# FFN-norm transposes: new PSUM bank layout, coarser semaphores between PE, ACT and DVE, and start-up ordering on the Vector queue

A Trainium2 kernel in raw Bass, reviewed for correctness before it was run.

## The reference

~~~python
import math
import jax, jax.numpy as jnp
from jax import lax
import numpy as np
D_MODEL = 1024
BATCH = 1
SEQ = 128
DEPTH = 4
DEC_BATCH = 1
DEC_SEQ = 256
PAST_LEN = 128
GRID_W = 64
N_MIXERS = 3
N_A = (DEPTH + 2) // 3
N_B = (DEPTH + 1) // 3
N_C = DEPTH // 3
N_MOD = 9
D_FF = ((8 * D_MODEL // 3 + 127) // 128) * 128
EPS = 1e-6
H_A = D_MODEL // 128
DK_A = 128
DV_A = 128
INNER_A = H_A * DV_A
CONV_K = 5
CHUNK = 64
H_B = D_MODEL // 128
DH_B = 64
Q_BLOCK = 128
ROPE_BASE = 10000.0
POOL_WINDOWS = (2, 4, 8, 16)
POOL_GW = D_MODEL // 4
kernel_name = 'hybrid_diffusion_prefix_trunk_step'
F32 = jnp.float32
def _rms(x, g):
    xf = x.astype(F32)
    y = xf * lax.rsqrt(jnp.mean(xf * xf, axis=-1, keepdims=True) + EPS) * g.astype(F32)
    return y.astype(x.dtype)
def _l2(x):
    xf = x.astype(F32)
    return xf * lax.rsqrt(jnp.sum(xf * xf, axis=-1, keepdims=True) + EPS)
def _modulation(cond, w, b):
    m = jax.nn.silu(cond) @ w + b
    return m.reshape(cond.shape[0], 1, N_MOD, D_MODEL)
def _adanorm(x, g, shift, scale):
    return _rms(x, g) * (1.0 + scale) + shift
def _half_ffn(x, m, j0, g, wg, wu, wd):
    h = _adanorm(x, g, m[:, :, j0], m[:, :, j0 + 1])
    f = (jax.nn.silu(h @ wg) * (h @ wu)) @ wd
    return x + 0.5 * m[:, :, j0 + 2] * f
def _dwconv_centred(x, w):
    k, ch = w.shape
    return lax.conv_general_dilated(x, w[:, None, :].astype(x.dtype), window_strides=(1,),
                                    padding=[(k // 2, k // 2)],
                                    dimension_numbers=('NWC', 'WIO', 'NWC'),
                                    feature_group_count=ch)
def _chunk_gated_delta(q, k, v, g, beta, s0):
    b, l, h, dk = q.shape
    dv = v.shape[-1]
    n = l // CHUNK
    ch = lambda t: t.reshape(b, n, CHUNK, h, t.shape[-1]).transpose(1, 0, 3, 2, 4)
    cg = lambda t: t.reshape(b, n, CHUNK, h).transpose(1, 0, 3, 2)
    q, k, v = ch(q) * (dk ** -0.5), ch(k), ch(v)
    gcum = jnp.cumsum(cg(g), axis=-1)
    beta = cg(beta)
    idx = jnp.arange(CHUNK)
    incl = idx[:, None] >= idx[None, :]
    strict = idx[:, None] > idx[None, :]
    diff = gcum[..., :, None] - gcum[..., None, :]
    decay = jnp.where(incl, jnp.exp(jnp.where(incl, diff, 0.0)), 0.0)
    kb = k * beta[..., None]
    lmat = jnp.where(strict, jnp.einsum('nbhid,nbhjd->nbhij', kb, k) * decay, 0.0)
    amat = lmat + jnp.eye(CHUNK, dtype=F32)
    rhs = jnp.concatenate([v * beta[..., None], kb * jnp.exp(gcum)[..., None]], axis=-1)
    sol = lax.linalg.triangular_solve(amat, rhs, left_side=True, lower=True, unit_diagonal=True)
    u, w = sol[..., :dv], sol[..., dv:]
    attn = jnp.einsum('nbhid,nbhjd->nbhij', q, k) * decay
    qg = q * jnp.exp(gcum)[..., None]
    kd = k * jnp.exp(gcum[..., -1:] - gcum)[..., None]
    glast = jnp.exp(gcum[..., -1])
    def step(s, xs):
        u_i, w_i, attn_i, qg_i, kd_i, gl_i = xs
        v_new = u_i - jnp.einsum('bhcd,bhde->bhce', w_i, s)
        o = jnp.einsum('bhcd,bhde->bhce', qg_i, s) + jnp.einsum('bhij,bhje->bhie', attn_i, v_new)
        s = s * gl_i[..., None, None] + jnp.einsum('bhcd,bhce->bhde', kd_i, v_new)
        return s, o
    s_fin, o = lax.scan(step, s0, (u, w, attn, qg, kd, glast))
    o = o.transpose(1, 0, 3, 2, 4).reshape(b, l, h, dv)
    return o, s_fin
def _gated_deltanet(h, w_in, conv_w, a_log, dt_bias, norm_g, w_out, s0_f, s0_b):
    b, l, _ = h.shape
    proj = h @ w_in
    qkv = jax.nn.silu(_dwconv_centred(proj[..., :3 * INNER_A], conv_w))
    z = proj[..., 3 * INNER_A:4 * INNER_A].reshape(b, l, H_A, DV_A)
    ab = proj[..., 4 * INNER_A:].astype(F32).reshape(b, l, 2, 2, H_A)
    q = _l2(qkv[..., :INNER_A].reshape(b, l, H_A, DK_A))
    k = _l2(qkv[..., INNER_A:2 * INNER_A].reshape(b, l, H_A, DK_A))
    v = qkv[..., 2 * INNER_A:].astype(F32).reshape(b, l, H_A, DV_A)
    g = -jnp.exp(a_log.astype(F32)) * jax.nn.softplus(ab[:, :, :, 0] + dt_bias.astype(F32))
    beta = jax.nn.sigmoid(ab[:, :, :, 1])
    o_f, s_f = _chunk_gated_delta(q, k, v, g[:, :, 0], beta[:, :, 0], s0_f.astype(F32))
    rev = lambda t: jnp.flip(t, axis=1)
    o_b, s_b = _chunk_gated_delta(rev(q), rev(k), rev(v), rev(g[:, :, 1]), rev(beta[:, :, 1]),
                                  s0_b.astype(F32))
    o = o_f + rev(o_b)
    o = _rms(o, norm_g) * jax.nn.silu(z.astype(F32))
    y = o.reshape(b, l, INNER_A).astype(h.dtype) @ w_out
    return y, s_f, s_b
def _rope_1d(x, pos):
    nf = x.shape[-1] // 2
    inv = ROPE_BASE ** (-jnp.arange(nf, dtype=F32) / nf)
    ang = pos.astype(F32)[:, None] * inv
    cos = jnp.cos(ang)[None, :, None, None, :]
    sin = jnp.sin(ang)[None, :, None, None, :]
    xf = x.astype(F32)
    x1, x2 = xf[..., :nf], xf[..., nf:]
    return jnp.concatenate([x1 * cos - x2 * sin, x2 * cos + x1 * sin], axis=-1).astype(x.dtype)
def _axial_rope(x, row, col):
    half = x.shape[-1] // 2
    return jnp.concatenate([_rope_1d(x[..., :half], row), _rope_1d(x[..., half:], col)], axis=-1)
def _diff_qkv(h, w_qkv):
    b, l, _ = h.shape
    qkv = (h @ w_qkv).reshape(b, l, 3, H_B, 2, DH_B)
    return qkv[:, :, 0], qkv[:, :, 1], qkv[:, :, 2].reshape(b, l, H_B, 2 * DH_B)
def _diff_lambda(lam_p, lam_init):
    lp = lam_p.astype(F32)
    return jnp.exp(jnp.sum(lp[0] * lp[1])) - jnp.exp(jnp.sum(lp[2] * lp[3])) + lam_init
def _diff_attend(q, k, v, lam, lam_init, norm_g, w_out):
    b, lq = q.shape[:2]
    nb = lq // Q_BLOCK
    qb = jnp.moveaxis(q.reshape(b, nb, Q_BLOCK, H_B, 2, DH_B), 1, 0)
    scale = DH_B ** -0.5
    def blk(qi):
        s = jnp.einsum('bqhcd,bkhcd->bhcqk', qi, k).astype(F32) * scale
        p = jax.nn.softmax(s, axis=-1)
        a = (p[:, :, 0] - lam * p[:, :, 1]).astype(v.dtype)
        return jnp.einsum('bhqk,bkhe->bqhe', a, v)
    o = lax.map(blk, qb)
    o = jnp.moveaxis(o, 0, 1).reshape(b, lq, H_B, 2 * DH_B)
    o = _rms(o, norm_g) * (1.0 - lam_init)
    return o.reshape(b, lq, H_B * 2 * DH_B) @ w_out
def _pool_mixer(h, w_pool, scale):
    b, l, d = h.shape
    hf = h.astype(F32)
    cs = jnp.concatenate([jnp.zeros((b, 1, d), F32), jnp.cumsum(hf, axis=1)], axis=1)
    t = jnp.arange(l)
    parts = []
    for gi, win in enumerate(POOL_WINDOWS):
        sl = slice(gi * POOL_GW, (gi + 1) * POOL_GW)
        lo = jnp.clip(t - win // 2, 0, l)
        hi = jnp.clip(t + win // 2, 0, l)
        cnt = (hi - lo).astype(F32)[None, :, None]
        csg = cs[:, :, sl]
        parts.append((csg[:, hi] - csg[:, lo]) / cnt - hf[:, :, sl])
    dlt = jnp.stack(parts, axis=2)
    y = jnp.einsum('blgc,gce->blge', dlt, w_pool.astype(F32)).reshape(b, l, d) * scale.astype(F32)
    return y.astype(h.dtype)
def setup_inputs(seed: int = 0) -> dict:
    key = jax.random.key(seed)
    ks = iter(jax.random.split(key, 40))
    D = D_MODEL
    def nrm(shape, s=1.0):
        return jax.random.normal(next(ks), shape, F32) * s
    inp = {}
    inp['x_prompt'] = nrm((BATCH, SEQ, D))
    inp['x_sample'] = nrm((DEC_BATCH, DEC_SEQ, D))
    inp['state_a'] = nrm((DEC_BATCH, N_A, 2, H_A, DK_A, DV_A), 0.1)
    inp['cache_k'] = nrm((DEC_BATCH, N_B, PAST_LEN, H_B, 2 * DH_B))
    inp['cache_v'] = nrm((DEC_BATCH, N_B, PAST_LEN, H_B, 2 * DH_B))
    inp['c'] = nrm((DEC_BATCH, D))
    inp['c_ctx'] = nrm((D,))
    inp['w_mod'] = nrm((DEPTH, D, N_MOD * D), 0.5 * D ** -0.5)
    inp['b_mod'] = nrm((DEPTH, N_MOD * D), 0.01)
    inp['norm_g'] = 1.0 + nrm((DEPTH, 3, D), 0.02)
    inp['ffn_wg'] = nrm((DEPTH, 2, D, D_FF), D ** -0.5)
    inp['ffn_wu'] = nrm((DEPTH, 2, D, D_FF), D ** -0.5)
    inp['ffn_wd'] = nrm((DEPTH, 2, D_FF, D), D_FF ** -0.5)
    inp['a_w_in'] = nrm((N_A, D, 4 * INNER_A + 4 * H_A), D ** -0.5)
    inp['a_conv'] = nrm((N_A, CONV_K, 3 * INNER_A), CONV_K ** -0.5)
    a_val = jax.random.uniform(next(ks), (N_A, 2, H_A), F32, minval=1.0, maxval=16.0)
    inp['a_A_log'] = jnp.log(a_val)
    dt = jnp.exp(jax.random.uniform(next(ks), (N_A, 2, H_A), F32,
                                    minval=math.log(1e-3), maxval=math.log(1e-1)))
    inp['a_dt_bias'] = dt + jnp.log(-jnp.expm1(-dt))
    inp['a_norm_g'] = 1.0 + nrm((N_A, DV_A), 0.02)
    inp['a_w_out'] = nrm((N_A, INNER_A, D), INNER_A ** -0.5)
    inp['b_w_qkv'] = nrm((N_B, D, 3 * H_B * 2 * DH_B), D ** -0.5)
    inp['b_lam'] = nrm((N_B, 4, DH_B), 0.1)
    inp['b_norm_g'] = 1.0 + nrm((N_B, 2 * DH_B), 0.02)
    inp['b_w_out'] = nrm((N_B, H_B * 2 * DH_B, D), (H_B * 2 * DH_B) ** -0.5)
    inp['c_w_pool'] = nrm((N_C, 4, POOL_GW, POOL_GW), POOL_GW ** -0.5)
    inp['c_scale'] = 1.0 + nrm((N_C, D), 0.02)
    inp['final_g'] = 1.0 + nrm((D,), 0.02)
    return inp
def reference(x_prompt, x_sample, state_a, cache_k, cache_v, c, c_ctx, w_mod, b_mod, norm_g,
              ffn_wg, ffn_wu, ffn_wd, a_w_in, a_conv, a_A_log, a_dt_bias, a_norm_g, a_w_out,
              b_w_qkv, b_lam, b_norm_g, b_w_out, c_w_pool, c_scale, final_g):
    bp, lp, _ = x_prompt.shape
    bs, ls, _ = x_sample.shape
    rows = ls // GRID_W
    row_pos = jnp.repeat(jnp.arange(rows), GRID_W)
    col_pos = jnp.tile(jnp.arange(GRID_W), rows)
    xp, xs = x_prompt, x_sample
    new_sa, new_k, new_v = [], [], []
    for i in range(DEPTH):
        kind, slot = i % N_MIXERS, i // N_MIXERS
        mp = _modulation(c_ctx[None, :], w_mod[i], b_mod[i])
        ms = _modulation(c, w_mod[i], b_mod[i])
        xp = _half_ffn(xp, mp, 0, norm_g[i, 0], ffn_wg[i, 0], ffn_wu[i, 0], ffn_wd[i, 0])
        xs = _half_ffn(xs, ms, 0, norm_g[i, 0], ffn_wg[i, 0], ffn_wu[i, 0], ffn_wd[i, 0])
        hp = _adanorm(xp, norm_g[i, 1], mp[:, :, 3], mp[:, :, 4])
        hs = _adanorm(xs, norm_g[i, 1], ms[:, :, 3], ms[:, :, 4])
        if kind == 0:
            wa = (a_w_in[slot], a_conv[slot], a_A_log[slot], a_dt_bias[slot], a_norm_g[slot], a_w_out[slot])
            z0 = jnp.zeros((bp, H_A, DK_A, DV_A), F32)
            yp, s_f, s_b = _gated_deltanet(hp, *wa, z0, z0)
            ys, _, _ = _gated_deltanet(hs, *wa, state_a[:, slot, 0], state_a[:, slot, 1])
            new_sa.append(jnp.stack([s_f, s_b], axis=1))
        elif kind == 1:
            lam_init = 0.8 - 0.6 * math.exp(-0.3 * i)
            lam = _diff_lambda(b_lam[slot], lam_init)
            qp, kp, vp = _diff_qkv(hp, b_w_qkv[slot])
            yp = _diff_attend(qp, kp, vp, lam, lam_init, b_norm_g[slot], b_w_out[slot])
            qs, ks_, vs = _diff_qkv(hs, b_w_qkv[slot])
            qs = _axial_rope(qs, row_pos, col_pos)
            ks_ = _axial_rope(ks_, row_pos, col_pos)
            ck = cache_k[:, slot].reshape(bs, cache_k.shape[2], H_B, 2, DH_B).astype(ks_.dtype)
            k_all = jnp.concatenate([ks_, ck], axis=1)
            v_all = jnp.concatenate([vs, cache_v[:, slot].astype(vs.dtype)], axis=1)
            ys = _diff_attend(qs, k_all, v_all, lam, lam_init, b_norm_g[slot], b_w_out[slot])
            new_k.append(kp.reshape(bp, lp, H_B, 2 * DH_B))
            new_v.append(vp)
        else:
            yp = _pool_mixer(hp, c_w_pool[slot], c_scale[slot])
            ys = _pool_mixer(hs, c_w_pool[slot], c_scale[slot])
        xp = xp + mp[:, :, 5] * yp
        xs = xs + ms[:, :, 5] * ys
        xp = _half_ffn(xp, mp, 6, norm_g[i, 2], ffn_wg[i, 1], ffn_wu[i, 1], ffn_wd[i, 1])
        xs = _half_ffn(xs, ms, 6, norm_g[i, 2], ffn_wg[i, 1], ffn_wu[i, 1], ffn_wd[i, 1])
    y_prompt = _rms(xp, final_g)
    y_sample = _rms(xs, final_g)
    state_a_new = jnp.stack(new_sa, axis=1)
    cache_k_new = jnp.stack(new_k, axis=1)
    cache_v_new = jnp.stack(new_v, axis=1)
    return (y_prompt, y_sample, state_a_new, cache_k_new, cache_v_new)
_drawn_inputs = setup_inputs
def setup_inputs(seed=0):
    import zlib
    import numpy as np
    out = dict(_drawn_inputs(seed))
    spreads = {}
    factors = {'a_norm_g': 8.0, 'b_norm_g': 92.78, 'c_scale': 138.377, 'final_g': 21.105}
    for name, (base, spread) in spreads.items():
        noise = np.random.default_rng([zlib.crc32(name.encode()), seed]).standard_normal(out[name].shape)
        drawn = base * np.exp(spread * noise) if base else spread * noise
        out[name] = __import__('jax').numpy.asarray(drawn.astype(out[name].dtype))
    for name, factor in factors.items():
        out[name] = (out[name] * factor).astype(out[name].dtype)
    return out
~~~

## The kernel before

This version failed with a data race:

~~~text
RaceCondition: Single-core race (core 0)
READ(ones_56) without proper synchronization with prior op WRITE(ones_56) which is Pool instruction #13, but this READ is only synchronized with Pool instructions through #4.
Prior Instruction I-895 :  PL Memset out=[dt.float32@ones_56_set:[[128, 128], [1, 128]]] mode=Const constant=1065353216 
Current Instruction I-5170 : DVE TensorCopy out=[dt.float32@rstd_bc_79_set+384:[[386, 128], [1, 2]]] in=[dt.float32@ones_56_set:[[128, 128], [1, 2]]]  update:S[bc_ones]++1
~~~

Parts that the change does not touch are left out, as marked.

~~~python
import math
import numpy as np
import concourse.bass as bass
from concourse import mybir
from concourse.alu_op_type import AluOpType as ALU
F32 = mybir.dt.float32
F32R = mybir.dt.float32r
BF16 = mybir.dt.bfloat16
ACT = mybir.ActivationFunctionType
AX = mybir.AxisListType
P = 128
D = 1024
KT = D // P
DEPTH = 4
TP, TS = 128, 256
T = TP + TS
TC = T + 2
NT = T // P
D_FF = 2816
FT = D_FF // P
N_MOD = 9
EPS = 1e-6
HEADS = D // P
CONV = 5
PAST = 128
DH = 64
CHANNEL_SPANS = ((0, TP), (TP, T))
PART = KT * P
POOL_WINDOWS = (2, 4, 8, 16)
GROUP = 4
LEVELS = (4, 5, 6)
WAVES = 3
MAPS = 48
BLK = 16
AB = 4 * HEADS
MOD_TILES = 2
MOD_UNITS = N_MOD * KT // MOD_TILES
MOD_PROLOGUE = 3 * KT // MOD_TILES
MOD_PER_FFN = 18
MOD_ON_PE = (1, 3, 5, 7, 9)
MOD_ON_DVE = tuple(m for m in range(MOD_PROLOGUE) if m not in MOD_ON_PE)
MOD_FIRST, MOD_LAST = 4, 2
assert MOD_PROLOGUE + MOD_FIRST + MOD_PER_FFN + MOD_LAST == MOD_UNITS
COL_NORM_G = 0
COL_MOD_B = COL_NORM_G + DEPTH * 3 * KT
COL_CONV = COL_MOD_B + DEPTH * N_MOD * KT
COL_A_NORM = COL_CONV + 2 * 24 * CONV
COL_B_NORM = COL_A_NORM + 2
COL_C_SCALE = COL_B_NORM + 1
COLS = COL_C_SCALE + KT
ROW_A_LOG, ROW_DT, ROW_LAM, ROWS = 0, 32, 64, 64 + 4 * DH
CONV_PAD = CONV // 2
CONV_W = CONV_PAD + TP + CONV_PAD + TS + CONV_PAD
CONV_OUT = CONV_W - 2 * CONV_PAD
CONV_PARTS = ((0, CONV_OUT // 2), (CONV_OUT // 2, CONV_OUT))
CONV_STEPS = (CONV - 1) * len(CONV_PARTS)
POOL_PAD = max(POOL_WINDOWS) // 2
POOL_W = POOL_PAD + TP + POOL_PAD + TS + POOL_PAD
POOL_OUT = POOL_W - 2 * POOL_PAD
SCRATCH_W = 392
LAM_INIT = 0.8 - 0.6 * math.exp(-0.3)
PROBS = 4
AT_NEG_MAX, AT_SUM, AT_RECIP, AT_SCALED, AT_LAM, AT_NEG_LAM, AT_NORM = 16, 24, 32, 40, 44, 46, 47
# ... lines 64 to 93 left out
def build(nc, inp, out, stages=3 * DEPTH):
# ... lines 95 to 139 left out
    NORMS = stages
# ... lines 141 to 188 left out
    KB = 1024
# ... lines 190 to 204 left out
    dn_const = place("dn_const", [P, 11 * BLK * 4], at=region_m + 8 * KB)
    level_mask = [dn_const[:, P * i:P * i + P] for i in range(len(LEVELS))]
    block_mask = dn_const[:, 3 * P:4 * P]
    neg_ident, above, below = (dn_const[:, 4 * P + 64 * i:4 * P + 64 * i + 64].bitcast(BF16) for i in range(3))
# ... lines 209 to 220 left out
    wk_at = [region_w + (32 + 2 * i) * KB for i in range(8)] + [region_r + (48 + 2 * i) * KB for i in range(3)] + [region_m + 13 * KB]
    wk = [place(f"wk{i}", [P, GROUP, P], at=at) for i, at in enumerate(wk_at)]
    W_Y = wk[8:12]
    decay_ring = wk[8:11]
    lb = place("lb", [P, 4, 33 * BLK], at=region_w + 32 * KB)
    bb = place("bb", [P, 4, BLK, BLK], at=region_w + 32 * KB + 4 * 33 * BLK * 4)
    sub_prod = place("sub_prod", [P, 900], at=region_w + 36 * KB + 4 * 33 * BLK * 4)
    sq_tmp = place("sq_tmp", [P, NT, HEADS, P], at=region_r + 12 * KB)
    at_q = place("at_q", [P, NT, D], at=region_r)
    at_k = place("at_k", [P, NT, D], at=region_r + 12 * KB)
    at_v = place("at_v", [P, NT, D], at=region_r + 24 * KB)
    past_k = place("past_k", [P, D], at=region_r + 36 * KB)
    past_v = place("past_v", [P, D], at=region_r + 40 * KB)
    at_o = place("at_o", [P, NT, HEADS, P], at=region_r)
    rope_a = place("rope_a", [P, D], at=region_r + 44 * KB)
    rope_b = place("rope_b", [P, D], at=region_r + 48 * KB)
    qT = place("qT", [P, HEADS, T], at=region_w)
    kT = place("kT", [P, HEADS, T + PAST], at=region_w + 12 * KB)
    prob = place("prob", [P, PROBS, 2, T], at=region_w + 28 * KB)
    probT = place("probT", [P, 2, T], at=region_w + 40 * KB)
    hpad = place("hpad", [P, KT, POOL_W], at=region_r)
    pool_tmp = place("pool_tmp", [P, 3, POOL_W], at=region_r + 14 * KB)
    inv_count = place("inv_count", [P, 4, POOL_OUT], at=region_r + 36 * KB)
    ps = [nc.alloc_psum_tensor(f"bank{i}", [P, 512], F32) for i in range(8)]
    BANK_GATE, BANK_UP = 6, 7
    NORM_BANK = (6, 7, 4, 5, 0, 1, 2, 3)
    FFN_NORM_BANK = (6, 7, 0, 1, 2, 3, 4, 5)
    BANK_RSTD, BANK_MOD = 4, 5
    PROJ_BANK = (6, 7, 5)
    sem = nc.alloc_semaphore
    consts_in = sem("consts_in")
    x_in = sem("x_in")
    cond_in, cond_ready = sem("cond_in"), sem("cond_ready")
    pool_init = sem("pool_init")
    raw_landed = [sem(f"raw_landed{i}") for i in range(2)]
    hi_ready, lo_ready = sem("hi_ready"), sem("lo_ready")
    part_done = [sem(f"part_done{q}") for q in range(3)]
    mod_landed = [sem(f"mod_landed{i}") for i in range(2)]
    mod_first_landed = [sem(f"mod_first_landed{i}") for i in range(len(mod_first))]
    mod_first_sum, mod_sum, mod_mm, mod_copied = (sem(n) for n in ("mod_first_sum", "mod_sum", "mod_mm", "mod_copied"))
    mask_in = sem("mask_in")
    scale_ready, diag_ready = sem("scale_ready"), sem("diag_ready")
    gate_mm, gate_ready = sem("gate_mm"), sem("gate_ready")
    res_prod, res_pool, res_dve = sem("res_prod"), sem("res_pool"), sem("res_dve")
    sumsq_ready, rstd_ready, xhat_ready = sem("sumsq_ready"), sem("rstd_ready"), sem("xhat_ready")
    sub_done, first_tap = sem("sub_done"), sem("first_tap")
    tr_ready, xn_ready, xT_ready = sem("tr_ready"), sem("xn_ready"), sem("xT_ready")
    tr_first, hi_first, hi_rest = sem("tr_first"), sem("hi_first"), sem("hi_rest")
    rdiag_ready, rstd_mm, rstd_copied = sem("rdiag_ready"), sem("rstd_mm"), sem("rstd_copied")
    bc_ones, shift_hi, gate_norm, up_norm = sem("bc_ones"), sem("shift_hi"), sem("gate_norm"), sem("up_norm")
    silu_done, prod_done, hid_hi_done, hid_done = (sem(s) for s in ("silu_done", "prod_done", "hid_hi_done", "hid_done"))
    dve_seq, act_seq, pool_seq = sem("dve_seq"), sem("act_seq"), sem("pool_seq")
    y_ready, stored = sem("y_ready"), sem("stored")
    oss_ready, orstd_ready, ohat_ready = sem("oss_ready"), sem("orstd_ready"), sem("ohat_ready")
    otr_ready, on_ready, ohi_ready, oT_ready = sem("otr_ready"), sem("on_ready"), sem("ohi_ready"), sem("oT_ready")
    osq_ready = sem("osq_ready")
    pad_zero, tile_used, conv_step, conv_silu = (sem(n) for n in ("pad_zero", "tile_used", "conv_step", "conv_silu"))
    sq_ready, ss_done, r_ready, unit_ready, z_ready = (sem(n) for n in ("sq_ready", "ss_done", "r_ready", "unit_ready", "z_ready"))
    tokT_done, tok_v, tok_k = sem("tokT_done"), sem("tok_v"), sem("tok_k")
    ab_rows_ready, ab_turned = sem("ab_rows_ready"), sem("ab_turned")
    ab_in, ab_exp, g_ready, gc_done = sem("ab_in"), sem("ab_exp"), sem("g_ready"), sem("gc_done")
    decay_in, decay_out, small_ready = sem("decay_in"), sem("decay_out"), sem("small_ready")
    state_in, state_stored = sem("state_in"), sem("state_stored")
    gcT_zero, gcT_in, gcT_turned, gcT_copied = (sem(n) for n in ("gcT_zero", "gcT_in", "gcT_turned", "gcT_copied"))
    kk_mm, kq_mm, kq_copied, att_done = sem("kk_mm"), sem("kq_mm"), sem("kq_copied"), sem("att_done")
    decay_mm, decay_exp, amap_done = sem("decay_mm"), sem("decay_exp"), sem("amap_done")
    bb_set, cc_ready, mask_copied, gathered = (sem(n) for n in ("bb_set", "cc_ready", "mask_copied", "gathered"))
    c0_sq, c0_scaled, o_sq, o_sum, o_root, o_scaled = (sem(n) for n in ("c0_sq", "c0_scaled", "o_sq", "o_sum", "o_root", "o_scaled"))
    w_mm, w_dve, w_act, w_pool = ([sem(f"w_{e}{j}") for j in range(4)] for e in ("mm", "dve", "act", "pool"))
# ... lines 290 to 295 left out
    CONSTS = 5
# ... lines 297 to 300 left out
    def xn_base(r):
        return KT * tail_index(r // 3)
    def added(r, t):
        return (res_pool, 4 * r + 2 * t + 2) if t < NT - 1 else (res_dve, 2 * r + 2)
    def mod_needed(r):
        layer, which = divmod(r, 3)
        return MOD_UNITS * layer + (which + 1) * 3 * KT // MOD_TILES
    def mod_operand(m):
        if m < len(mod_first):
            return mod_first[m][:], mod_first_landed[m], 16
        return mod_raw[:, m % 2], mod_landed[m % 2], 16 * ((m - len(mod_first)) // 2 + 1)
# ... lines 312 to 336 left out
    CHUNK_OF = ((0, 0), (1, 2), (2, 1))
    MAP_ORDER = ((0, 0), (0, 1), (1, 0), (2, 0), (1, 1), (2, 1))
    N_MAP, N_DECAY = len(MAP_ORDER), 4 * len(MAP_ORDER)
# ... lines 340 to 346 left out
    W_C = [[wk[j][:] for j in range(4)]] + [[of_wave(amap, w, j) for j in range(4)] for w in range(2)]
    W_B = [[wk[4 + j][:] for j in range(4)], [wk[4 + j][:] for j in (0, 1)] + [wk[j][:] for j in (2, 3)],
           [wk[4 + j][:] for j in (0, 1)] + [of_wave(amap, 0, j) for j in (2, 3)]]
    first_sq = att[:, 0:HEADS]
    W_O = [None] + [[of_wave(att, w, j) for j in range(4)] for w in range(2)]
    OUT_ORDER = (2, 3, 0, 1)
    def solved(w, j):
        return (W_B if j >= 2 else W_C)[w][j]
    EVENTS = {
# ... lines 356 to 366 left out
    SM_X, SM_G, SM_GC, SM_TOTAL, SM_EG, SM_GLAST, SM_EKD, SM_NBEG, SM_BETA, SM_B, SM_ABS, SM_NSP = range(12)
    SM_GB, SM_NEG = SM_X, SM_ABS
# ... lines 369 to 387 left out
    def _(sp):
        def load_unit(unit):
# ... lines 390 to 409 left out
            else:
                src = inp["c_w"]
            sp.dma_start(dst, src).then_inc(raw_landed[unit.slot], 16)
        def load_mod(m, slot, layer, unit):
            sp.wait_ge(*mod_count(m - 1))
# ... lines 415 to 418 left out
        for m in range(MOD_PROLOGUE):
            dst, landed, _ = mod_operand(m)
            src = inp["mod_rows"][MOD_ON_PE.index(m)] if m in MOD_ON_PE else inp["mod_w"][0, m]
            sp.dma_start(dst.rearrange("p t c -> p (t c)"), src).then_inc(landed, 16)
            if m >= MOD_PROLOGUE - 2:
                load_unit(Unit(phases[0], m - MOD_PROLOGUE + 2))
# ... lines 425 to 477 left out
    def _(pool):
        steps = Steps(pool, pool_seq)
        pool.dma_start(cols[:], inp["cols"]).then_inc(consts_in, 16)
        pool.dma_start(ident[:], inp["ident"]).then_inc(consts_in, 16)
        for t in range(NT):
            src = inp["x_prompt"] if t == 0 else inp["x_sample"][(t - 1) * P:t * P]
# ... lines 484 to 488 left out
        pool.memset(bias_eps[:], EPS)
        pool.memset(neg_half[:], -0.5).then_inc(pool_init, 1)
        pool.wait_ge(pool_init, 1)
        def root(span, mean_of, ready):
            steps.settle(pool.tensor_scalar(rstd[:, span], sumsq[:, span], 1.0 / mean_of, EPS, ALU.mult, ALU.add))
# ... lines 494 to 497 left out
        def residual(r):
            for t in range(NT - 1):
                for half in range(2):
                    span = slice(512 * half, 512 * half + 512)
                    pool.wait_ge(res_prod, 6 * r + 2 * t + half + 1)
                    pool.tensor_tensor(x[:, t, span], x[:, t, span], xhat[:, t, span], ALU.add).then_inc(res_pool, 1)
            for t in range(NT):
# ... lines 505 to 521 left out
        def delta_net(layer):
# ... lines 523 to 553 left out
            for e, (c, quad) in enumerate(MAP_ORDER):
                pool.wait_ge(kq_copied, N_MAP * a + e + 1)
                for d in range(2):
                    i = map_at(wave_of(c, d), d, quad)
                    pool.wait_ge(decay_exp, N_DECAY * a + 2 * (N_MAP + e) + d + 1)
                    pool.tensor_tensor(att[:, i:i + GROUP], att[:, i:i + GROUP], kq_copy[e][:], ALU.mult).then_inc(att_done, 1)
            def scaled_values(j, w, dst):
                d, quad = divmod(j, 2)
                c = CHUNK_OF[w][d]
                pool.tensor_tensor(dst, dn_v[:, c, heads_of(quad)], small(SM_BETA, c, d, quad), ALU.mult).then_inc(w_pool[j], 1)
            def spread_next(w):
                for j in range(4):
# ... lines 566 to 622 left out
        for t in range(NT):
            pool.wait_ge(y_ready, t + 1)
            dst = out["y_prompt"] if t == 0 else out["y_sample"][(t - 1) * P:t * P]
            pool.dma_start(dst, xhat[:, t]).then_inc(stored, 16)
    @block.scalar
    def _(act):
        steps = Steps(act, act_seq)
        def round_part(unit, q):
# ... lines 631 to 637 left out
            w = unit.width(q)
            act.activation(split_hi[:, unit.slot, q, 0:w], raw[:, unit.slot, q, 0:w], ACT.Copy).then_inc(hi_ready, 1)
        def round_unit(unit):
            for q in range(3):
# ... lines 642 to 645 left out
        act.wait_ge(x_in, 16 * NT)
        for t in range(NT):
            if t:
                act.wait_ge(sumsq_ready, t)
            act.activation(scratch[:].rearrange("p r c -> p (r c)")[:, 0:D], x[:, t], ACT.Square,
                           accum_out=sumsq[:, t:t + 1]).then_inc(sumsq_ready, 1)
        act.wait_ge(*mod_count(6))
        act.wait_ge(mod_mm, 3)
        act.wait_ge(consts_in, 16 * CONSTS)
        round_unit(Unit(phases[0], 0))
        def gate_rows(r):
            for i in range(4):
                act.wait_ge(gate_mm, 4 * r + i + 1)
                act.activation(gate_bc[:, i // 2, (i % 2) * 512:(i % 2) * 512 + 512], ps[i][:], ACT.Copy).then_inc(gate_ready, 1)
        def square(r, t):
            act.wait_ge(*added(r - 1, t))
            act.activation(xhat[:, t], x[:, t], ACT.Square, accum_out=sumsq[:, t:t + 1]).then_inc(sumsq_ready, 1)
        def ffn_norm(r, f):
            if r:
                square(r, 0)
            act.wait_ge(scale_ready, r + 1)
            for k in range(KT):
                act.wait_ge(tr_first, KT * f + k + 1)
                act.activation(xT_hi[:, k, 0:TP], ps[FFN_NORM_BANK[k]][:, 0:TP], ACT.Copy, scale=scale_col[:, k, 0:1]).then_inc(hi_first, 1)
            for k in range(KT):
                act.wait_ge(tr_ready, KT * r + k + 1)
                act.activation(xT_hi[:, k, TP:T], ps[FFN_NORM_BANK[k]][:, TP:T], ACT.Copy, scale=scale_col[:, k, 1:2]).then_inc(hi_rest, 1)
            if r:
                square(r, 1)
                square(r, 2)
        def norm(r, to_pad=False):
            for t in range(NT):
                square(r, t)
            if r == NORMS:
                return
            gate_rows(r)
            par, v0 = vec_of(r)
            act.wait_ge(scale_ready, r + 1)
            for k in range(KT):
                act.wait_ge(tr_ready, KT * r + k + 1)
                if k >= 4 and not to_pad:
                    act.wait_ge(xT_ready, xT_base(r) + k - 3)
                if k == 0 and to_pad:
                    act.wait_ge(hpad_zero, 1)
                for c, (lo, hi) in enumerate(CHANNEL_SPANS):
                    pad = POOL_PAD * (c + 1)
                    dst = hpad[:, k, lo + pad:hi + pad] if to_pad else scratch[:, k % 4, lo:hi]
                    ins = act.activation(dst, ps[NORM_BANK[k]][:, lo:hi], ACT.Identity,
                                         bias=modv[:, par, v0 + k, c:c + 1], scale=scale_col[:, k, c:c + 1])
                ins.then_inc(hpad_ready if to_pad else xn_ready, 1)
        def ffn(ph, r):
            f = ph.index
            s0 = FT * f
            def body(b, first, last):
                for u in range(2):
                    k = u if first else ph.units - 2 + u if last else u
                    unit = Unit(ph, k, 0 if first or last else b)
                    nxt = following(unit) if (last and u == 1) else Unit(ph, k + 1, 0 if first or last else b)
                    j = unit.local
                    par = u % 2
                    if nxt:
                        round_part(nxt, 0)
                        round_part(nxt, 1)
                    if first and u == 0:
                        act.wait_ge(rstd_mm, f + 1)
                        act.activation(rstd_bc[:, 0:T], ps[BANK_RSTD][:, 0:T], ACT.Copy).then_inc(rstd_copied, 1)
                    act.wait_ge(gate_norm, s0 + j + 1)
                    if not (first and f == 0):
                        act.wait_ge(prod_done, s0 + j - 1)
                    for c, (lo, hi) in enumerate(CHANNEL_SPANS):
                        ins = act.activation(silu_g[:, par, lo:hi], gate_n[:, par, lo:hi], ACT.Silu, bias=gate_n[:, par, T + c:T + c + 1])
                    ins.then_inc(silu_done, 1)
                    act.wait_ge(prod_done, s0 + j + 1)
                    if not (first):
                        act.wait_ge(part_done[2], done(unit, 2) - 2)
                    act.activation(hid_hi[:, par], hidden[:, par], ACT.Copy).then_inc(hid_hi_done, 1)
                    if first and u == 0:
                        gate_rows(r)
# ... lines 724 to 726 left out
        def proj_a(ph):
            a = ph.index // 3
            def copy_padded(i, w, unit, q):
# ... lines 730 to 741 left out
                weight = cols[:, bass.ds(COL_CONV + 24 * CONV * a + CONV * i, 1)]
                act.activation(scratch[:, 2 + w % 2, 0:CONV_OUT], scratch[:, w % 2, 0:CONV_OUT], ACT.Copy, scale=weight).then_inc(first_tap, 1)
            def silu(i, w):
                act.wait_ge(conv_step, CONV_STEPS * (24 * a + i + 1))
# ... lines 746 to 767 left out
            for k in range(8, ph.units):
                unit = Unit(ph, k)
                nxt = Unit(ph, k + 1) if k + 1 < ph.units else None
                for q in range(3):
# ... lines 772 to 776 left out
                    act.wait_ge(part_done[q], done(unit, q))
                    act.activation(qkvz[:, i], ps[PROJ_BANK[i % 3]][:, 0:T], ACT.Copy).then_inc(tile_used, 1)
                    for e in (2 * (i - 24), 2 * (i - 24) + 1):
                        act.wait_ge(ss_done, 16 * a + e + 1)
# ... lines 781 to 783 left out
                        steps.settle(act.activation(row, ps[e % 2][:, 0:T], ACT.Ln, bias=bias_eps[:, 0:1]))
                        act.activation(row, row, ACT.Exp, scale=-0.5).then_inc(r_ready, 1)
            def turned_values(heads):
                for h in heads:
                    act.wait_ge(tokT_done, 16 * a + h + 1)
                    act.activation(dn_v[:, :, h], ps[2 + h % 2][:, 0:T].rearrange("p (c e) -> p c e", c=NT), ACT.Copy).then_inc(tok_v, 1)
            turned_values(range(0, HEADS // 2))
            act.wait_ge(ab_in, a + 1)
# ... lines 792 to 799 left out
            act.wait_ge(gcT_zero, a + 1)
            act.activation(gcT[0:MAPS], ps[5][0:MAPS, 0:T].rearrange("p (i c) -> p i c", i=3), ACT.Copy).then_inc(gcT_copied, 1)
            act.wait_ge(decay_in, a + 1)
            act.activation(flat(SM_EG), flat(SM_GC), ACT.Exp)
            act.activation(flat(SM_GLAST), flat(SM_TOTAL), ACT.Exp)
            act.activation(flat(SM_EKD), flat(SM_EKD), ACT.Exp).then_inc(decay_out, 1)
        def delta_net(layer):
            a = layer // 3
            def decay(n, dst, c, d, quad, which):
                act.wait_ge(decay_mm, N_DECAY * a + n + 1)
                for h in range(GROUP):
# ... lines 811 to 820 left out
            for e, (c, quad) in enumerate(MAP_ORDER):
                act.wait_ge(kq_mm, N_MAP * a + e + 1)
                act.activation(kq_copy[e][:].rearrange("p h c -> p (h c)"), ps[6 + e % 2][:], ACT.Copy).then_inc(kq_copied, 1)
                for d in range(2):
                    i = map_at(wave_of(c, d), d, quad)
                    decay(2 * N_MAP + 2 * e + d, att[:, i:i + GROUP], c, d, quad, SM_NEG)
            for h in range(HEADS):
                act.wait_ge(tokT_done, 16 * a + HEADS + h + 1)
                act.activation(dn_k[:, :, h], ps[2 + h % 4][:, 0:T].rearrange("p (c e) -> p c e", c=NT), ACT.Copy).then_inc(tok_k, 1)
            act.activation(qkvz[:, 24:32].rearrange("p h t -> p (h t)"), qkvz[:, 24:32].rearrange("p h t -> p (h t)"),
                           ACT.Silu).then_inc(z_ready, 1)
            for w in range(WAVES):
                def mm(j, name):
                    act.wait_ge(w_mm[j], event("mm", j, a, w, name))
                for lev in LEVELS[:-1]:
                    for j in range(4):
                        mm(j, f"t{lev}")
                        act.activation(W_B[w][j].rearrange("p h c -> p (h c)"), ps[4 + j][:], ACT.Copy).then_inc(w_act[j], 1)
                for j in range(4 if w else 0):
                    d, quad = divmod(j, 2)
# ... lines 841 to 847 left out
                for j in range(4):
                    mm(j, "vn")
                    act.activation(W_Y[j][:].rearrange("p h c -> p (h c)"), ps[j if w else 4 + j][:], ACT.Copy).then_inc(w_act[j], 1)
                for j in range(0 if w else 4):
                    d, quad = divmod(j, 2)
                    mm(j, "ds")
                    act.activation(state[:, d, heads_of(quad)].rearrange("p h c -> p (h c)"), ps[4 + j][:], ACT.Copy).then_inc(w_act[j], 1)
            for j in OUT_ORDER:
                d, quad = divmod(j, 2)
# ... lines 857 to 859 left out
        def tail(layer, kind, out_ph):
# ... lines 861 to 864 left out
            for h in range(HEADS):
# ... lines 866 to 868 left out
                else:
                    act.wait_ge(otr_ready, HEADS * m + h + 1)
                    if h >= 4:
                        act.wait_ge(oT_ready, oT_base(layer) + h - 3)
                    act.activation(row, ps[6 + h % 2][:, 0:T], ACT.Copy, scale=at_small[:, AT_NORM:AT_NORM + 1]).then_inc(on_ready, 1)
                    act.wait_ge(on_ready, HEADS * layer + h + 1)
                act.activation(xT_hi[:, h], row, ACT.Copy).then_inc(ohi_ready, 1)
                if h in (1, 5):
                    round_unit(Unit(out_ph, 1 + h // 5))
# ... lines 878 to 880 left out
        def attention(ph):
# ... lines 882 to 899 left out
            for h in range(HEADS):
                act.wait_ge(head_tr, 2 * h + 1)
                act.activation(qT[:, h], ps[h % 2][:, 0:T], ACT.Copy, scale=DH ** -0.5).then_inc(q_head, 1)
            items = NT * HEADS
            for i in range(items + 2):
# ... lines 905 to 914 left out
                if i >= 2:
# ... lines 916 to 918 left out
                    if j >= 2:
                        act.wait_ge(ao_done, j - 1)
                    act.activation(probT[:, par, 0:keys], ps[4 * par + 2][:, 0:keys], ACT.Copy).then_inc(pT_copied, 1)
            act.wait_ge(ao_done, items)
            act.wait_ge(ao_copied, items)
            act.wait_ge(prob_done, items)
            act.wait_ge(cache_out, 32)
        def pooling(ph):
            round_unit(following(Unit(ph, 0)))
            layer = ph.index
            for k in range(KT):
                act.wait_ge(on_ready, KT * layer + k + 1)
                act.activation(xT_hi[:, k], scratch[:, k % 4, 0:T], ACT.Copy).then_inc(ohi_ready, 1)
        for r in range(NORMS):
            phs = by_stage[r]
# ... lines 934 to 950 left out
    def _(dve):
# ... lines 952 to 969 left out
        def gates(r):
# ... lines 971 to 979 left out
            else:
                steps.settle(dve.tensor_copy(gate_col[:], gate))
            if r:
                dve.wait_ge(gate_mm, 4 * r)
            for c in range(2):
                i = ident[:].rearrange("p (o c) -> p o c", o=1).to_broadcast([P, KT, P])
                dve.tensor_tensor(diag[:, c], i, gate_col[:, :, c:c + 1].to_broadcast([P, KT, P]),
                                  ALU.mult).then_inc(diag_ready, 1)
        def scales(r):
            par, v0 = vec_of(r)
            steps.settle(dve.tensor_scalar(scale_col[:], modv[:, par, v0 + KT:v0 + 2 * KT], 1.0, None, ALU.add))
            g = cols[:, COL_NORM_G + KT * r:COL_NORM_G + KT * (r + 1)].rearrange("p (k o) -> p k o", o=1)
            dve.tensor_tensor(scale_col[:], scale_col[:], g.to_broadcast([P, KT, 2]), ALU.mult).then_inc(scale_ready, 1)
        def normalised_rows(r):
            for t in range(NT):
                dve.wait_ge(rstd_ready, NT * r + t + 1)
                dve.tensor_scalar(xhat[:, t], x[:, t], rstd[:, t:t + 1], None, ALU.mult).then_inc(xhat_ready, 1)
        def ffn_norm(r, f):
            par, v0 = vec_of(r)
            unit = Unit(by_stage[r][0], 0)
            shift = modv[:, par, v0:v0 + KT]
            dve.tensor_copy(xS_hi[:, :, T:TC], shift).then_inc(shift_hi, 1)
            dve.tensor_copy(rstd_bc[:, T:TC], ones[:, 0:2]).then_inc(bc_ones, 1)
            dve.wait_ge(shift_hi, f + 1)
            dve.tensor_tensor(xS_lo[:, :, T:TC], shift, f32(xS_hi[:, :, T:TC]), ALU.subtract)
            if r == 0:
                rest_part(unit, 0)
            for c, (lo, hi) in enumerate(CHANNEL_SPANS):
                for k in range(KT):
                    if r == 0 and c and k == KT // 2:
                        rest_part(unit, 1)
                    dve.wait_ge(hi_rest if c else hi_first, KT * f + k + 1)
                    ins = dve.scalar_tensor_tensor(xT_lo[:, k, lo:hi], ps[FFN_NORM_BANK[k]][:, lo:hi], scale_col[:, k, c:c + 1],
                                                   f32(xT_hi[:, k, lo:hi]), ALU.mult, ALU.subtract)
                    if c:
                        ins.then_inc(xT_ready, 1)
            if r == 0 or by_stage[r - 1][0].name == "ffn":
                rest_part(unit, 2)
            for t in range(NT):
                dve.wait_ge(rstd_ready, NT * r + t + 1)
                dve.tensor_scalar(rstd_diag[:, t], ident[:], rstd[:, t:t + 1], None, ALU.mult).then_inc(rdiag_ready, 1)
            if r == 0:
                gates(0)
        def norm(r, to_pad=False):
            normalised_rows(r)
            rest_part(Unit(by_stage[r][0], 0), 2)
            if to_pad:
                return
            for k in range(KT):
                dve.wait_ge(xn_ready, xn_base(r) + k + 1)
                row = scratch[:, k % 4, 0:T]
                steps.settle(dve.tensor_copy(xT_hi[:, k], row))
                dve.tensor_tensor(xT_lo[:, k], row, f32(xT_hi[:, k]), ALU.subtract).then_inc(xT_ready, 1)
        def ffn(ph, r):
            f = ph.index
# ... lines 1035 to 1070 left out
        def residual(r, last_unit):
            dve.wait_ge(gate_ready, 4 * r + 4)
            for i in range(2 * NT):
# ... lines 1074 to 1079 left out
                span = slice(512 * half, 512 * half + 512)
                dve.tensor_tensor(xhat[:, t, span], ps[i][:], gate_bc[:, min(t, 1), span], ALU.mult).then_inc(res_prod, 1)
            for half in range(2):
                span = slice(512 * half, 512 * half + 512)
                dve.wait_ge(res_prod, 6 * r + 2 * NT - 1 + half)
                dve.tensor_tensor(x[:, NT - 1, span], x[:, NT - 1, span], xhat[:, NT - 1, span], ALU.add).then_inc(res_dve, 1)
        def proj_a(ph):
            a = ph.index // 3
            def convolve(i, w):
                dve.wait_ge(first_tap, 24 * a + i + 1)
                for tap in range(1, CONV):
                    weight = cols[:, bass.ds(COL_CONV + 24 * CONV * a + CONV * i + tap, 1)]
                    for part, (lo, hi) in enumerate(CONV_PARTS):
                        src, dst = scratch[:, w % 2, lo + tap:hi + tap], scratch[:, 2 + w % 2, lo:hi]
                        if tap > 1:
                            dve.wait_ge(conv_step, CONV_STEPS * (24 * a + i) + len(CONV_PARTS) * (tap - 2) + part + 1)
                        dve.scalar_tensor_tensor(dst, src, weight, dst, ALU.mult, ALU.add).then_inc(conv_step, 1)
            def body(b, first):
                for u in range(2):
# ... lines 1099 to 1265 left out
        def tail(layer, kind, out_ph):
# ... lines 1267 to 1275 left out
            for h in range(HEADS):
# ... lines 1277 to 1283 left out
                dve.wait_ge(ohi_ready, HEADS * layer + h + 1)
                dve.tensor_tensor(xT_lo[:, h], row, f32(xT_hi[:, h]), ALU.subtract).then_inc(oT_ready, 1)
                if h == 0:
                    rest_part(Unit(out_ph, 0), 1)
# ... lines 1288 to 1354 left out
        def pooling(ph):
            layer = ph.index
            dve.wait_ge(count_in, 16)
            def rest(k):
                dve.wait_ge(ohi_ready, KT * layer + k + 1)
                dve.tensor_tensor(xT_lo[:, k], scratch[:, k % 4, 0:T], f32(xT_hi[:, k]), ALU.subtract).then_inc(oT_ready, 1)
            for k in range(KT):
                dve.wait_ge(hpad_ready, k + 1)
# ... lines 1363 to 1386 left out
        dve.wait_ge(consts_in, 16 * CONSTS)
        dve.wait_ge(mod_mm, len(MOD_ON_PE))
        of_pe = modv[:, 0].rearrange("p (u w) c -> p u (w c)", w=2 * MOD_TILES)[:, 0:len(MOD_ON_PE), 2 * MOD_TILES:4 * MOD_TILES]
        dve.tensor_copy(of_pe, ps[BANK_MOD][:, 0:4 * len(MOD_ON_PE)].rearrange("p (u w) -> p u w", w=4)).then_inc(mod_copied, 1)
        dve.wait_ge(mod_copied, 1)
        vectors(0)
        for r in range(NORMS):
# ... lines 1394 to 1413 left out
        dve.wait_ge(rstd_ready, NT * NORMS + NT)
        dve.wait_ge(count_in, 16 * (stages > 7) + 16)
        for t in range(NT):
            steps.settle(dve.tensor_scalar(xhat[:, t], x[:, t], rstd[:, t:t + 1], None, ALU.mult))
            dve.tensor_tensor(xhat[:, t], xhat[:, t], final_row[:], ALU.mult).then_inc(y_ready, 1)
    @block.tensor
    def _(pe):
        def three(out, w_hi, w_lo, a_hi, a_lo, start, stop, weights_stationary=True):
            pairs = ((w_hi, a_hi), (w_hi, a_lo), (w_lo, a_hi))
            for i, (w, a) in enumerate(pairs if weights_stationary else ((w_hi, a_hi), (w_lo, a_hi), (w_hi, a_lo))):
                lhsT, rhs = (w, a) if weights_stationary else (a, w)
                ins = pe.matmul(out, lhsT, rhs, start=start and i == 0, stop=stop and i == 2)
            return ins
        def gate_rows(r):
            pe.wait_ge(diag_ready, 2 * r + 2)
            for i in range(4):
                if r:
                    pe.wait_ge(res_prod, 6 * (r - 1) + i + 1)
                d = diag[:, i // 2].rearrange("p k c -> p (k c)")
                pe.matmul(ps[i][:], ones[:], d[:, (i % 2) * 512:(i % 2) * 512 + 512], start=True, stop=True).then_inc(gate_mm, 1)
        def ffn_norm(r, f):
            def turn(t, k):
                return pe.transpose(ps[FFN_NORM_BANK[k]][:, t * P:(t + 1) * P], x[:, t, k * P:(k + 1) * P], ident[:])
            early = range(KT - 2) if r else range(KT - 1)
            if r == 0:
                pe.wait_ge(x_in, 16 * NT)
            for t in range(NT - 1):
                if r:
                    pe.wait_ge(*added(r - 1, t))
                for k in early:
                    if r and t == 0 and k >= 2:
                        pe.wait_ge(res_prod, 6 * (r - 1) + k - 1)
                    ins = turn(t, k)
                    if t == 0:
                        ins.then_inc(tr_first, 1)
            if r == 0:
                for k in early:
                    turn(NT - 1, k).then_inc(tr_ready, 1)
            for k in range(len(early), KT):
                if r:
                    pe.wait_ge(res_prod, 6 * (r - 1) + k - 1)
                else:
                    pe.wait_ge(mod_copied, 1)
                turn(0, k).then_inc(tr_first, 1)
                turn(1, k)
            if r:
                pe.wait_ge(*added(r - 1, NT - 1))
            for k in range(0 if r else len(early), KT):
                turn(NT - 1, k).then_inc(tr_ready, 1)
        def rstd_rows(f):
            pe.wait_ge(rdiag_ready, NT * (f + 1))
            pe.matmul(ps[BANK_RSTD][:, 0:T], ones[:], rstd_diag[:].rearrange("p t c -> p (t c)"), start=True, stop=True).then_inc(rstd_mm, 1)
        def norm(r):
            gate_rows(r)
            for first in (0, KT // 2):
                if first:
                    pe.wait_ge(gate_ready, 4 * r + 4)
                for t in range(NT):
                    if not first:
                        pe.wait_ge(xhat_ready, NT * (r // 3) + t + 1)
                    for k in range(first, first + KT // 2):
                        ins = pe.transpose(ps[NORM_BANK[k]][:, t * P:(t + 1) * P], xhat[:, t, k * P:(k + 1) * P], ident[:])
                        if t == NT - 1:
                            ins.then_inc(tr_ready, 1)
        def ffn(ph, r):
            f = ph.index
            s0 = FT * f
            xb = xT_base(r)
            def down(unit, par, count, first, last):
                pe.wait_ge(hid_done, count)
# ... lines 1484 to 1590 left out
        def delta_net(layer):
# ... lines 1592 to 1648 left out
            pe.wait_ge(small_ready, a + 1)
            pe.matmul(ps[7][:, 0:P], ident[:], block_mask, start=True, stop=True).then_inc(mask_copied, 1)
            for w in range(WAVES):
                dv = lambda j, name, at=w: pe.wait_ge(w_dve[j], event("dve", j, a, at, name))
# ... lines 1653 to 1666 left out
                def z_product(j, lev):
# ... lines 1668 to 1679 left out
                    four(4 + j, lambda h: left[:, h], lambda h: right[:, h]).then_inc(w_mm[j], 1)
                def turn(j):
                    for h in range(GROUP):
                        ins = pe.transpose(ps[4 + j][:, h * P:(h + 1) * P], W_C[w][j][:, h], ident[:])
# ... lines 1684 to 1728 left out
        def tail(layer, out_ph, o):
# ... lines 1730 to 1732 left out
            else:
                pe.wait_ge(c0_scaled, layer // 3 + 1)
            def turn(h):
                if o is dn_o and h % GROUP == 0:
                    pe.wait_ge(o_scaled, 4 * (layer // 3) + 3 + h // GROUP)
# ... lines 1738 to 1851 left out
        pe.wait_ge(consts_in, 16 * CONSTS)
        pe.wait_ge(pool_init, 1)
        for r in range(NORMS):
            phs = by_stage[r]
# ... lines 1856 to 1938 left out
OUTS = (("y_prompt", (TP, D)), ("y_sample", (TS, D)), ("state", (2, 2, HEADS, P, P)), ("cache_k", (TP, D)), ("cache_v", (TP, D)))
def program(nc, arrays, stages=3 * DEPTH):
    inp = {n: nc.dram_tensor(n, list(v.shape), F32, kind="ExternalInput").ap() for n, v in arrays.items()}
    out = {n: nc.dram_tensor("out_" + n, list(s), F32, kind="ExternalOutput").ap() for n, s in OUTS}
# ... lines 1943 to 1954 left out
~~~

## The change

The FFN norm transposes the unnormalised residual into PSUM, scales it per channel and splits it into a rounded high part (ACT) and a remainder (DVE). The change packs the transposes by token group: the eight prompt tiles go four to a bank in banks 6 and 7, and the eight 256-column sample tiles go two to a bank in banks 0 to 3. Banks 4 and 5 stay free for the rstd broadcast and the modulation product. Handshakes become one per bank instead of one per tile, `tr_ready` is left to the mixer norm alone, and DVE waits for Pool's start-up memsets before it copies `ones`.

~~~diff
--- before.py
+++ after.py
@@ -243,10 +243,13 @@
     inv_count = place("inv_count", [P, 4, POOL_OUT], at=region_r + 36 * KB)
     ps = [nc.alloc_psum_tensor(f"bank{i}", [P, 512], F32) for i in range(8)]
     BANK_GATE, BANK_UP = 6, 7
     NORM_BANK = (6, 7, 4, 5, 0, 1, 2, 3)
-    FFN_NORM_BANK = (6, 7, 0, 1, 2, 3, 4, 5)
     BANK_RSTD, BANK_MOD = 4, 5
+    def turned(k, c):
+        if c:
+            return ps[k // 2][:, k % 2 * TS:k % 2 * TS + TS]
+        return ps[6 + k // 4][:, k % 4 * TP:k % 4 * TP + TP]
     PROJ_BANK = (6, 7, 5)
     sem = nc.alloc_semaphore
     consts_in = sem("consts_in")
     x_in = sem("x_in")
@@ -264,9 +267,9 @@
     res_prod, res_pool, res_dve = sem("res_prod"), sem("res_pool"), sem("res_dve")
     sumsq_ready, rstd_ready, xhat_ready = sem("sumsq_ready"), sem("rstd_ready"), sem("xhat_ready")
     sub_done, first_tap = sem("sub_done"), sem("first_tap")
     tr_ready, xn_ready, xT_ready = sem("tr_ready"), sem("xn_ready"), sem("xT_ready")
-    tr_first, hi_first, hi_rest = sem("tr_first"), sem("hi_first"), sem("hi_rest")
+    tr_first, tr_rest, hi_first, hi_rest = (sem(n) for n in ("tr_first", "tr_rest", "hi_first", "hi_rest"))
     rdiag_ready, rstd_mm, rstd_copied = sem("rdiag_ready"), sem("rstd_mm"), sem("rstd_copied")
     bc_ones, shift_hi, gate_norm, up_norm = sem("bc_ones"), sem("shift_hi"), sem("gate_norm"), sem("up_norm")
     silu_done, prod_done, hid_hi_done, hid_done = (sem(s) for s in ("silu_done", "prod_done", "hid_hi_done", "hid_done"))
     dve_seq, act_seq, pool_seq = sem("dve_seq"), sem("act_seq"), sem("pool_seq")
@@ -663,14 +666,19 @@
         def ffn_norm(r, f):
             if r:
                 square(r, 0)
             act.wait_ge(scale_ready, r + 1)
-            for k in range(KT):
-                act.wait_ge(tr_first, KT * f + k + 1)
-                act.activation(xT_hi[:, k, 0:TP], ps[FFN_NORM_BANK[k]][:, 0:TP], ACT.Copy, scale=scale_col[:, k, 0:1]).then_inc(hi_first, 1)
-            for k in range(KT):
-                act.wait_ge(tr_ready, KT * r + k + 1)
-                act.activation(xT_hi[:, k, TP:T], ps[FFN_NORM_BANK[k]][:, TP:T], ACT.Copy, scale=scale_col[:, k, 1:2]).then_inc(hi_rest, 1)
+            for c, (lo, hi) in enumerate(CHANNEL_SPANS):
+                for k in range(KT):
+                    if c == 0 and k % 4 == 0:
+                        act.wait_ge(tr_first, 2 * f + k // 4 + 1)
+                    if c and k % 2 == 0:
+                        act.wait_ge(tr_rest, 4 * f + k // 2 + 1)
+                    ins = act.activation(xT_hi[:, k, lo:hi], turned(k, c), ACT.Copy, scale=scale_col[:, k, c:c + 1])
+                    if c == 0 and k % 4 == 3:
+                        ins.then_inc(hi_first, 1)
+                    if c and k % 2:
+                        ins.then_inc(hi_rest, 1)
             if r:
                 square(r, 1)
                 square(r, 2)
         def norm(r, to_pad=False):
@@ -681,9 +689,9 @@
             gate_rows(r)
             par, v0 = vec_of(r)
             act.wait_ge(scale_ready, r + 1)
             for k in range(KT):
-                act.wait_ge(tr_ready, KT * r + k + 1)
+                act.wait_ge(tr_ready, KT * (r // 3) + k + 1)
                 if k >= 4 and not to_pad:
                     act.wait_ge(xT_ready, xT_base(r) + k - 3)
                 if k == 0 and to_pad:
                     act.wait_ge(hpad_zero, 1)
@@ -997,8 +1005,10 @@
         def ffn_norm(r, f):
             par, v0 = vec_of(r)
             unit = Unit(by_stage[r][0], 0)
             shift = modv[:, par, v0:v0 + KT]
+            if r == 0:
+                dve.wait_ge(pool_init, 1)
             dve.tensor_copy(xS_hi[:, :, T:TC], shift).then_inc(shift_hi, 1)
             dve.tensor_copy(rstd_bc[:, T:TC], ones[:, 0:2]).then_inc(bc_ones, 1)
             dve.wait_ge(shift_hi, f + 1)
             dve.tensor_tensor(xS_lo[:, :, T:TC], shift, f32(xS_hi[:, :, T:TC]), ALU.subtract)
@@ -1007,10 +1017,13 @@
             for c, (lo, hi) in enumerate(CHANNEL_SPANS):
                 for k in range(KT):
                     if r == 0 and c and k == KT // 2:
                         rest_part(unit, 1)
-                    dve.wait_ge(hi_rest if c else hi_first, KT * f + k + 1)
-                    ins = dve.scalar_tensor_tensor(xT_lo[:, k, lo:hi], ps[FFN_NORM_BANK[k]][:, lo:hi], scale_col[:, k, c:c + 1],
+                    if c == 0 and k % 4 == 0:
+                        dve.wait_ge(hi_first, 2 * f + k // 4 + 1)
+                    if c and k % 2 == 0:
+                        dve.wait_ge(hi_rest, 4 * f + k // 2 + 1)
+                    ins = dve.scalar_tensor_tensor(xT_lo[:, k, lo:hi], turned(k, c), scale_col[:, k, c:c + 1],
                                                    f32(xT_hi[:, k, lo:hi]), ALU.mult, ALU.subtract)
                     if c:
                         ins.then_inc(xT_ready, 1)
             if r == 0 or by_stage[r - 1][0].name == "ffn":
@@ -1431,36 +1444,23 @@
                     pe.wait_ge(res_prod, 6 * (r - 1) + i + 1)
                 d = diag[:, i // 2].rearrange("p k c -> p (k c)")
                 pe.matmul(ps[i][:], ones[:], d[:, (i % 2) * 512:(i % 2) * 512 + 512], start=True, stop=True).then_inc(gate_mm, 1)
         def ffn_norm(r, f):
-            def turn(t, k):
-                return pe.transpose(ps[FFN_NORM_BANK[k]][:, t * P:(t + 1) * P], x[:, t, k * P:(k + 1) * P], ident[:])
-            early = range(KT - 2) if r else range(KT - 1)
             if r == 0:
                 pe.wait_ge(x_in, 16 * NT)
-            for t in range(NT - 1):
+            for t in range(NT):
                 if r:
                     pe.wait_ge(*added(r - 1, t))
-                for k in early:
-                    if r and t == 0 and k >= 2:
-                        pe.wait_ge(res_prod, 6 * (r - 1) + k - 1)
-                    ins = turn(t, k)
-                    if t == 0:
+                    if t == 1:
+                        pe.wait_ge(res_prod, 6 * (r - 1) + 4)
+                for k in range(KT):
+                    at = (t - 1) * P
+                    dst = turned(k, 1)[:, at:at + P] if t else turned(k, 0)
+                    ins = pe.transpose(dst, x[:, t, k * P:(k + 1) * P], ident[:])
+                    if t == 0 and k % 4 == 3:
                         ins.then_inc(tr_first, 1)
-            if r == 0:
-                for k in early:
-                    turn(NT - 1, k).then_inc(tr_ready, 1)
-            for k in range(len(early), KT):
-                if r:
-                    pe.wait_ge(res_prod, 6 * (r - 1) + k - 1)
-                else:
-                    pe.wait_ge(mod_copied, 1)
-                turn(0, k).then_inc(tr_first, 1)
-                turn(1, k)
-            if r:
-                pe.wait_ge(*added(r - 1, NT - 1))
-            for k in range(0 if r else len(early), KT):
-                turn(NT - 1, k).then_inc(tr_ready, 1)
+                    if t == NT - 1 and k % 2:
+                        ins.then_inc(tr_rest, 1)
         def rstd_rows(f):
             pe.wait_ge(rdiag_ready, NT * (f + 1))
             pe.matmul(ps[BANK_RSTD][:, 0:T], ones[:], rstd_diag[:].rearrange("p t c -> p (t c)"), start=True, stop=True).then_inc(rstd_mm, 1)
         def norm(r):
~~~

## The check

The check is the build for the chip, then a run in the instruction-level simulator with its race detector on. The run must end, and the outputs must be finite and agree with the reference within bounds. The ways it can end:

A. it passes
B. a data race: two accesses to the same memory (SBUF, PSUM or DRAM) that nothing orders, a PSUM bank conflict among them
C. a semaphore race: a wait that different increments can meet, or an increment or clear that is not ordered with a wait and can change what the wait sees
D. deadlock or hang: instructions wait on each other for ever, whether the build finds the cycle, the simulator stops, or the run times out
E. NaN or inf turns up in an output or on the way
F. wrong values: finite, but they differ from the reference by more than the check allows
G. a read of memory that was never written or still holds another tile's data, or an access out of bounds
H. the build refuses the kernel: no space, an operand or instruction that the hardware rules do not allow, or a check of the builder such as low-precision accumulation
I. the chip stops the program with an error

## The review, before the run

**The reported race.** DVE reads `ones[:, 0:2]` at r = 0, and Pool's memset of it was unordered. The new `dve.wait_ge(pool_init, 1)` sits before that read. `pool_init` is raised by the `neg_half` memset. The `ones` memset is not shown, but PE relies on the same `pe.wait_ge(pool_init, 1)` before using `ones`, so it should come earlier on Pool. Later trips inherit the order. Safe.

**Bank geometry.** `turned(k, 0)` is bank 6 + k//4 at column 128·(k%4), ending at 512. `turned(k, 1)` is bank k//2 at column 256·(k%2), also ending at 512. No tile straddles a bank and none overlap. Each transpose overwrites and nothing accumulates, so clearing the bank's written bits loses no data (Trainium skill, PSUM page).

**PE against ACT.**
- `tr_first` rises at k = 3 and k = 7 of t = 0, two per FFN. ACT waits for 2f+1 and 2f+2, each naming a finished bank.
- `tr_rest` rises at odd k of t = 2, four per FFN. By then t = 1 and t = 2 of both tiles in the bank are written. ACT waits for 4f + k//2 + 1.
- PE never writes a bank that ACT is reading.

**ACT against DVE.** `hi_first` rises after ACT's fourth tile of a bank, `hi_rest` after its second. DVE waits for 2f + k//4 + 1 and 4f + k//2 + 1. ACT has left a bank before DVE enters it, so the two never share one. The last `hi_rest` is at k = 7, so a later `scales` also follows all of ACT's reads of `scale_col`.

**Reuse from the previous stage (r > 0).**
- Banks 0–3 are read by the residual products. PE waits for `res_prod` at 6(r−1)+4 before t = 1, which covers exactly those four.
- Banks 6 and 7 were last read before the residual. `added(r - 1, 0)` comes through Pool from DVE's later `res_prod`, so it covers them.

**Reuse afterwards.**
- The gate and up matmuls write banks 6 and 7. The first `xT_ready` comes in the c = 1 pass, after every c = 0 read by ACT and DVE.
- Bank 4 is written by `rstd_rows` after `rdiag_ready`, which follows DVE's residual read of bank 4.
- `gate_rows` writes banks 0–3. It needs all eight `xT_ready` behind it. Its place in PE's FFN body is not shown, but those banks held transposes before too.
- Bank 5 loses its `mod_copied` wait on PE. No transpose goes there now. The next writer should be the down projection, behind `hid_done`, and DVE copied bank 5 long before that.

**`tr_ready`.** Only PE's `norm` raises it, eight per mixer. ACT now waits for KT·(r//3)+k+1; r = 1, 4, 7, 10 give bases 0, 8, 16, 24. A leftover wait with the old base would hang, but none is visible.

**Deadlock.** PE's t = 2 needs `res_dve`, which DVE raises in the preceding residual. ACT's high parts need only PE and `scale_ready`, not DVE's remainders. The squares for t = 1 and 2 follow them, and DVE's rstd diagonal waits on Pool after that. No cycle.

**Shapes and numerics.** Operands are [P, 128] or [P, 256] on all sides. Both halves of every sample tile are written before they are read. Columns T:TC of `xS_hi`, `xS_lo` and `rstd_bc` are filled before the first `xT_ready`. Applying rstd after the matmul, with the shift carried as two extra columns scaled by 1, is algebraically the same adanorm.

**Least trust.** The earlier version stopped at the first FFN, so the 386-column gate/up path (`gate_n`, `up_norm`, `bc_ones`, `rstd_copied`) has not been shown to run to the end. Much of its DVE and PE code is not shown. A missing same-engine wait there is the likeliest remaining fault.

Chances: A 0.68, B 0.13, C 0.03, D 0.05, E 0.02, F 0.05, G 0.02, H 0.01, I 0.01.

Forecast: A.

## The result

The version passed the check. It also gave the right result on a Trainium2 chip.

## Why

**The start-up read of `ones`.** This is the one point that two runs bear on. The earlier version stopped at DVE's copy from `ones`: the read was ordered with Pool only through instruction 4, while the memset was instruction 13. The new version places `dve.wait_ge(pool_init, 1)` ahead of that copy at r == 0, and the race is gone. `pool_init` is raised by the `neg_half` memset, and one wait is enough for all later trips of the in-order DVE queue. The same wait placed after the `rstd_bc` copy would have left the race as it was.

**Engines sharing a bank.** Packing several tiles into one bank is safe because each handshake covers a whole bank.
- Banks 6 and 7 hold the prompt tiles. PE raises `tr_first` only at k = 3 and k = 7 of t = 0, and does not write those two banks again inside `ffn_norm`.
- Banks 0 to 3 hold the sample tiles. PE raises `tr_rest` at odd k of t = 2, when the t = 1 and t = 2 parts of both tiles in the bank are written.
- ACT raises `hi_first` after its fourth tile of a bank and `hi_rest` after its second, so DVE enters a bank that ACT has left.

Keeping the old increment on every tile would have broken this. DVE could then read tile 0 of bank 6 while ACT read tile 1 of the same bank. The Trainium skill's PSUM page lists two reads by different engines in one bank and quadrant as a collision, whichever columns they touch.

In the old layout, PE signalled `tr_first` for column group 0 of a bank and later wrote group 1 of the same bank. No printed wait put ACT's read between the two. The split by token group removes that overlap. The old layout with only the new `pool_init` wait was not run.

**Counts.** Each FFN gives two `tr_first`, two `hi_first`, four `tr_rest` and four `hi_rest`. The waits reach exactly 2f+2 and 4f+4. `tr_ready` now rises only in PE's `norm`, eight times per mixer, and ACT waits for `KT * (r // 3) + k + 1`. Had `KT * r` stayed, ACT in `norm(1)` would wait for 9. PE's eight increments for that norm come earlier and stop at 8, and the next come only in `norm(4)`, so ACT would wait for ever.

**Reuse across stages.** The residual products read banks 0 to 5 in order. Before t = 1 overwrites banks 0 to 3, PE waits for `res_prod` at 6(r−1)+4, so the first four products are done. That wait is in fact implied by `added(r - 1, 1)`: Pool's fourth add itself waits for `res_prod` at 6(r−1)+4. For t = 0, `added(r - 1, 0)` stands behind DVE's second product, and so behind DVE's earlier reads of banks 6 and 7.

**Bank 5.** The transposes no longer touch banks 4 and 5, so dropping PE's `mod_copied` wait takes away nothing that `ffn_norm` needs.

**Not settled.** No run takes the new waits or the new layout out one at a time, so apart from the `ones` race these explanations rest on reading and counting. The left-out FFN body passed as a whole; which of its lines guard bank 5 and `gate_rows` is not shown by any run.

## On a chip

On silicon PSUM may still hold the has-written bits of an earlier kernel, which the Trainium skill's PSUM page says persist; the printed matmuls in `gate_rows` and `rstd_rows` open with `start=True`, while `three` takes its flag from callers that are not printed and the flag inside `pe.transpose` is not in the code. The chip result was right, which shows that run came out well but does not by itself prove the ordering for every timing.

## The review in hindsight

The forecast was right. The deciding step was treating a bank as the unit of ordering: "ACT has left a bank before DVE enters it, so the two never share one", together with the counts of two and four per FFN and the new base for `tr_ready`.

Two weaknesses remain. "Each transpose overwrites and nothing accumulates" was taken as given. The skill page says that a transpose never accumulates, whatever its flag, for 1- and 2-byte elements; it also calls four transposes packed into one bank fine when each carries `first_mm`. These write F32 banks and the flag inside `pe.transpose` is not printed; the right values now bear the assumption out. The review also did not compare with the old layout, where PE's t = 1 write returned to a bank that `tr_first` had already handed to ACT. Seeing that would have shown one thing the split by token group gains.

The place given least trust, the 386-column path, held.

## What to carry to other kernels

When several tiles are packed into the same quadrants of one PSUM bank, check that every handshake that hands that bank from one engine to another covers the whole bank and not one tile: wait for the producer's last write and for each reader's last read, and check that the bank's next writer waits for the last reader. When an increment leaves one path, recount every wait on that semaphore with the trip numbers, since a base that was right before can become unreachable. A constant filled by one engine at start-up needs a wait on each engine that reads it; a wait on another engine's queue does not serve unless it is passed on.
